# A change to a kernel

A Trainium2 kernel in raw Bass. Each change is traced through the code before it is run; then its result is given, and at the end why.

## The inputs

From the reference program:

~~~python
D_MODEL = 1024
BATCH = 1
SEQ = 256
DEPTH = 2
N_A_LAYERS = DEPTH // 2
N_B_LAYERS = DEPTH - N_A_LAYERS
N_DENSE_LAYERS = (DEPTH + 1) // 2
N_MOE_LAYERS = DEPTH // 2
N_META = 16
RG_BLOCK_WIDTH = 128
D_RNN = (4 * D_MODEL // 3) // RG_BLOCK_WIDTH * RG_BLOCK_WIDTH
N_RG_BLOCKS = D_RNN // RG_BLOCK_WIDTH
CONV_WIDTH = 4
RG_C = 8.0
N_HEADS = D_MODEL // 64
QK_NOPE = 64
QK_ROPE = 32
V_HEAD = 64
KV_LORA = D_MODEL // 4
Q_LORA = 3 * D_MODEL // 8
ROPE_THETA = 10000.0
Q_BLOCK = 128
D_FF = 3 * D_MODEL
N_EXPERTS = 8
TOP_K = 2
E_FF = 7 * D_MODEL // 2
RMS_EPS = 1e-6
kernel_name = "yoco_rglru_mla_moe_hybrid"
~~~

The reference program's inputs, by name, type and shape:

~~~text
x: float32 [1, 256, 1024]
meta_tokens: float32 [16, 1024]
a_pre_norm: float32 [1, 1024]
a_w_in: float32 [1, 1024, 2560]
a_conv_w: float32 [1, 4, 1280]
a_conv_b: float32 [1, 1280]
a_gate_a_w: float32 [1, 10, 128, 128]
a_gate_a_b: float32 [1, 1280]
a_gate_x_w: float32 [1, 10, 128, 128]
a_gate_x_b: float32 [1, 1280]
a_lambda: float32 [1, 1280]
a_w_out: float32 [1, 1280, 1024]
a_post_norm: float32 [1, 1024]
kv_norm: float32 [1024]
kv_w_dkv: float32 [1024, 288]
kv_latent_norm: float32 [256]
kv_w_ukv: float32 [256, 2048]
b_pre_norm: float32 [1, 1024]
b_w_dq: float32 [1, 1024, 384]
b_q_norm: float32 [1, 384]
b_w_uq: float32 [1, 384, 1536]
b_w_o: float32 [1, 1024, 1024]
b_post_norm: float32 [1, 1024]
f_pre_norm: float32 [1, 1024]
f_w_gate_up: float32 [1, 1024, 6144]
f_w_down: float32 [1, 3072, 1024]
f_post_norm: float32 [1, 1024]
m_pre_norm: float32 [1, 1024]
m_router_w: float32 [1, 1024, 8]
m_router_b: float32 [1, 8]
m_w_gate_up: float32 [1, 8, 1024, 7168]
m_w_down: float32 [1, 8, 3584, 1024]
m_post_norm: float32 [1, 1024]
~~~

## The kernel

This version passes the check below. Parts that the changes do not touch are left out, as marked.

~~~python
from contextlib import ExitStack
import numpy as np
import concourse.bass as bass
from concourse import mybir
ALU = mybir.AluOpType
ACT = mybir.ActivationFunctionType
F32 = mybir.dt.float32
F32R = mybir.dt.float32r
I32 = mybir.dt.int32
AX_X = mybir.AxisListType.X
P = 128
D = 1024
KD = D // P
META, SEQ = 16, 256
T = META + SEQ
XB = [(0, 128), (128, 128), (256, 16)]
# ... lines 17 to 21 left out
ALL, REAL = slice(0, T), slice(META, T)
RNN = 1280
RB = RNN // P
HB = RB // 2
CONV = 4
HEADS, NOPE, ROPE, VD = 16, 64, 32, 64
QK = NOPE + ROPE
# ... lines 29 to 33 left out
EF = 3584
NT = 512
UT = EF // NT
# ... lines 37 to 39 left out
RAW, SPLIT = 6, 3
LAG = 2
BANKS = 6
# ... lines 43 to 49 left out
NPARAM = _n
CONST = {}
_n = 0
for _name, _w in (("ident", P), ("ones", P), ("tri", P), ("iota", P), ("valid", NB), ("expert", 3 * NE),
                  ("mask0", META + 128), ("mask1", T), ("cos", T), ("sin", T)):
    CONST[_name] = (_n, _n + _w)
# ... lines 56 to 63 stand in the diff
        plan += [("f_gate", j, KD * 256), ("f_up", j, KD * 256)]
    plan += [("f_down", j, KD * 256) for j in range(12)]
    plan += [("dkv", 0, KD * LORA), ("dkr", 0, KD * ROPE), ("dq", 0, KD * 256), ("dq", 1, KD * 128)]
    plan += [("ukv", j, KL * D) for j in range(2)]
    plan += [("uq", j, KQ * 4 * QK) for j in range(4)]
    plan += [("b_out", j, KD * 256) for j in range(4)]
    return plan
PLAN = chunk_plan()
CH = {(name, j): n for n, (name, j, _) in enumerate(PLAN)}
# ... lines 73 to 82 stand in the diff
    plan += [("f_down", m, "A") for m in range(KD)] + [("ckv", m, "A") for m in range(KL)] + [("krope", 0, "V")]
    plan += [("cq", m, "A") for m in range(KQ)]
    for half in range(2):
        plan += [("kn", 4 * half + m, "A") for m in range(4)] + [("v", (b, half), "A") for b in range(3)]
    def queries(g):
        return [("qn", 2 * g, "A"), ("qn", 2 * g + 1, "A"), ("qro", g, "V"), ("qsw", g, "V")]
    plan += queries(0)
# ... lines 90 to 95 left out
    plan += [("pt", h, "A") for h in range(HEADS - LAG, HEADS)]
    plan += [("b_out", m, "A") for m in range(KD)]
    return plan
TILES = tile_plan()
TN = {(name, j): n for n, (name, j, _) in enumerate(TILES)}
EMPTIED = [sum(x[2] == TILES[n][2] for x in TILES[:n + 1]) for n in range(len(TILES))]
NORMS = [("a", KD), ("ao", KD), ("f", KD), ("fo", KD), ("b", KD), ("ckv", KL), ("cq", KQ), ("bo", KD)]
# ... lines 103 to 114 stand in the diff
        d = dst[:, 0:k * 3 * ROPE].rearrange("p (k n) -> p k n", k=k)
        h = ROPE // 2
        return [(d[:, :, 0:h], s[:, :, h:ROPE]), (d[:, :, h:ROPE], s[:, :, 0:h]),
                (d[:, :, ROPE:2 * ROPE], s), (d[:, :, 2 * ROPE:3 * ROPE], s)]
    if name == "uq":
        s = src[:, 0:k * 4 * QK].rearrange("p (k h n) -> p k h n", k=k, h=4)
# ... lines 121 to 135 left out
def yoco_kernel(nc, w, params, consts, gain_rows, x_tok, out):
    with ExitStack() as ctx:
        def sb(name, shape, dt=F32, stack=None):
            return (stack or ctx).enter_context(nc.sbuf_tensor(name, shape, dt))
        def sem(name):
            return ctx.enter_context(nc.semaphore(name))
# ... lines 142 to 144 left out
        par = sb("par", [P, NPARAM])
        con = sb("con", [P, NCONST])
        small = sb("small", [P, 256])
# ... lines 148 to 150 left out
        def pr(name, c=None):
            a, b = PARAM[name]
            return par[:, a:b] if c is None else par[:, a + c:a + c + 1]
# ... lines 154 to 156 left out
        ident, ones, eps = cn("ident"), cn("ones"), pr("eps")
        body = ExitStack()
        hT = sb("hT", [P, KD, T], stack=body)
        rstd = sb("rstd", [P, 2, T], stack=body)
        u_hi = sb("u_hi", [P, KD, T], F32R, stack=body)
        u_lo = sb("u_lo", [P, KD, T], F32R, stack=body)
        mix_sq = sb("mix_sq", [P, 2 * KD, T], stack=body)
# ... lines 164 to 176 stand in the diff
            f_silu = sb("f_silu", [P, 2, T], stack=ph)
            f_h = sb("f_h", [P, 4, T], stack=ph)
            hid_hi = sb("hid_hi", [P, KF, T], F32R, stack=ph)
            hid_lo = sb("hid_lo", [P, KF, T], F32R, stack=ph)
        with ExitStack() as ph:
            qT_odd = sb("qT_odd", [QK, 4, SEQ], stack=ph)
# ... lines 183 to 215 left out
        y_exp = sb("y_exp", [P, D])
        sel = sb("sel", [P, NB, P], F32R)
        selT = sb("selT", [P, NB, P])
        grow = sb("grow", [P, D])
        rbias = sb("rbias", [P, NE])
        rt = sb("rt", [P, 10, 3 * NE])[:, :, 0:NB * NE]
# ... lines 222 to 228 stand in the diff
        sq_ready, root_taken, norm_f32, act_hi, act_lo, res_scaled, res_done = (
            sem("sq_ready"), sem("root_taken"), sem("norm_f32"), sem("act_hi"), sem("act_lo"), sem("res_scaled"),
# ... lines 231 to 239 stand in the diff
        krope_done, krope_copied, qrope_done = sem("krope_done"), sem("krope_copied"), sem("qrope_done")
        exp_done, prob_done = sem("exp_done"), sem("prob_done")
        gw_done, rstd_t = sem("gw_done"), sem("h_std_done")
        h_lo_done, logit_in, logit_exp, assigned = (
            sem("h_lo_done"), sem("logit_in"), sem("logit_exp"), sem("assigned"))
        rounds_ready = sem("rounds_ready")
        h_tok_done = sem("h_tok_done")
        sel_done, x_hi_done, x_lo_done, selT_done, gate_done = (
            sem("sel_done"), sem("x_hi_done"), sem("x_lo_done"), sem("selT_done"), sem("gate_done"))
        silu_done, eh_done, eh_hi_done, eh_lo_done = (
            sem("silu_done"), sem("eh_done"), sem("eh_hi_done"), sem("eh_lo_done"))
        y_done, added = sem("y_done"), sem("added")
        h_hi_done, xs_done = sem("h_hi_done"), sem("xs_done")
        mrs_done = sem("mrs_done")
        loop_step = sem("loop_step")
        fin_sum, fin_std, fin_done, out_written = (
            sem("fin_sum"), sem("fin_std"), sem("fin_done"), sem("out_written"))
# ... lines 257 to 262 stand in the diff
        w_in, w_ao, w_gu, w_dn = (rows(w[n][0]) for n in ("a_w_in", "a_w_out", "f_w_gate_up", "f_w_down"))
        w_dq, w_uq, w_bo = (rows(w[n][0]) for n in ("b_w_dq", "b_w_uq", "b_w_o"))
        w_dkv, w_ukv = rows(w["kv_w_dkv"]), rows(w["kv_w_ukv"])
        ga, gx = (w[n][0].rearrange("n c d -> c n d") for n in ("a_gate_a_w", "a_gate_x_w"))
        def source(name, j):
# ... lines 268 to 274 stand in the diff
                "f_down": lambda: w_dn[:, KD * (j % 3):KD * (j % 3) + KD, 256 * (j // 3):256 * (j // 3) + 256],
                "dkv": lambda: w_dkv[:, :, 0:LORA],
                "dkr": lambda: w_dkv[:, :, LORA:LORA + ROPE],
                "dq": lambda: w_dq[:, :, 256 * j:min(256 * j + 256, QLORA)],
                "ukv": lambda: w_ukv[:, :, D * j:D * j + D],
# ... lines 280 to 292 left out
        def _(pe):
            count = [0]
            def mark(ins, *keys):
                ins.then_inc(pe_done, 1)
                count[0] += 1
                for key in keys:
# ... lines 299 to 305 stand in the diff
                n = CH[(name, j)]
                pe.wait_ge(lo_done, n + 1)
                return split_views(n, w_hi), split_views(n, w_lo)
            def product(o, a, b, start, stop):
                nc.tensor.matmul(o, a[0], b[0], start=start, stop=False)
                nc.tensor.matmul(o, a[0], b[1], start=False, stop=False)
                return nc.tensor.matmul(o, a[1], b[0], start=False, stop=stop)
            def columns_tile(name, m, wc, c0, act, kn, width=P, *keys, need=None, ready=None, at=ALL):
                ps = bank_of(name, m)
                for k in range(kn):
                    if need:
                        pe.wait_ge(act_lo, PART[need] + k + 1)
                    if ready:
                        pe.wait_ge(ready, k + 1)
                    last = product(ps[0:width, at], [x[:, k, c0:c0 + width] for x in wc],
                                   [x[:, k, at] for x in act], k == 0, k == kn - 1)
                mark(last, ("tile", TN[(name, m)]), *keys)
            def sum_block(name, src, k):
# ... lines 324 to 326 left out
                if k == kn - 1:
                    mark(last, ("sum", name))
            def sum_taken(name):
                for k in range(KD):
                    pe.wait_ge(sq_ready, SQ[name] + k + 1)
                    sum_block(name, sq[:, k, :], k)
            def sum_emptied(name, tile, m, src):
# ... lines 334 to 361 stand in the diff
                    columns_tile("y", m, wc, P * (m % 2), u, KD, P, *([("chunk", CH[("y", j)])] if m % 2 else []))
            for m in range(KD):
                columns_tile("a_out", m, chunk("a_out", m), 0, (xc_hi, xc_lo), RB, P, ("chunk", CH[("a_out", m)]),
                             ready=None if m else z_lo)
# ... lines 366 to 371 stand in the diff
                    wc = chunk(key, j)
                    for m in (2 * j, 2 * j + 1):
                        columns_tile(name, m, wc, P * (m % 2), u, KD, P, *([("chunk", CH[(key, j)])] if m % 2 else []),
                                     need="f" if (name, m) == ("f_g", 0) else None)
            for q in range(KD // 2):
                ps = [bank_of("f_down", 2 * q + i) for i in range(2)]
                for r in range(3):
                    wc = chunk("f_down", 3 * q + r)
# ... lines 380 to 397 left out
            wc = chunk("dkv", 0)
            for m in range(KL):
                columns_tile("ckv", m, wc, P * m, u, KD, P, *([("chunk", CH[("dkv", 0)])] if m else []),
                             need=None if m else "kv")
# ... lines 402 to 410 left out
            pe.wait_ge(act_lo, PART["ckv"] + KL)
            for half in range(2):
                wc = chunk("ukv", half)
# ... lines 414 to 448 left out
            def queries(g):
                wc = chunk("uq", g)
                for i, (name, m) in enumerate((("qn", 2 * g), ("qn", 2 * g + 1), ("qro", g), ("qsw", g))):
                    columns_tile(name, m, wc, P * i, (cq_hi, cq_lo), KQ, P, *([("chunk", CH[("uq", g)])] if i == 3 else []),
                                 at=REAL)
# ... lines 454 to 471 left out
            for j in range(4):
                wc = chunk("b_out", j)
                for m in (2 * j, 2 * j + 1):
                    columns_tile("b_out", m, wc, P * (m % 2), u, KD, P, *([("chunk", CH[("b_out", j)])] if m % 2 else []),
                                 need=None if m else "o", at=REAL)
# ... lines 477 to 540 left out
            def expert(it):
# ... lines 542 to 557 left out
                for j in range(UT):
                    if j >= 2:
                        pe.wait_ge(eh_done, it * UT + (j - 1))
                    for g in range(2):
                        ps = banks[2 * (j % 2) + g]
                        for kh in range(2):
                            c = 4 * j + 2 * g + kh
                            wc = echunk(c)
# ... lines 566 to 580 left out
                for d in range(KE // 2):
                    wc = echunk(4 * UT + d)
# ... lines 583 to 621 left out
        def at(eng, *key):
            eng.wait_ge(pe_done, step[key if len(key) > 1 else key[0]])
        def at_tile(eng, name, j):
            at(eng, "tile", TN[(name, j)])
            return banks[TN[(name, j)] % BANKS]
        def at_expert(eng, it, *key):
            eng.wait_ge(pe_done, it * step["per_expert"] + step[("e",) + key])
        def at_last(eng, rounds, i):
            eng.wait_ge(pe_done, rounds * (NE * step["per_expert"]) + (step[("last_scattered", i)] - step["per_expert"]))
        def slot_free(eng, n):
            if n >= SPLIT:
                at(eng, "chunk", n - SPLIT)
        def slot_free_in_loop(eng, it, c):
            if c >= SPLIT:
                at_expert(eng, it, "chunk", c - SPLIT)
            else:
# ... lines 638 to 648 stand in the diff
                sp.dma_start(raw[n % RAW][:, 0:cols].rearrange("p (k n) -> p k n", k=src.shape[1]), src)\
                    .then_inc(landed[n % RAW], 16)
            def expert_loads(it, e, chunks=EC):
                up = w["m_w_gate_up"][0, bass.ds(e, 1)].rearrange("a (k p) n -> p (a k) n", p=P)
                dn = w["m_w_down"][0, bass.ds(e, 1)].rearrange("a (k p) n -> p (a k) n", p=P)
                for c in range(chunks):
                    slot = (NC0 + c) % RAW
                    sp.wait_ge(lo_done, it * EC + (NC0 + c - RAW + 1))
                    if c < 4 * UT:
                        j, g, kh = c // 4, c // 2 % 2, c % 2
                        src = up[:, 4 * kh:4 * kh + 4, EF * g + NT * j:EF * g + NT * j + NT]
                    else:
                        f = 2 * (c - 4 * UT)
                        src = dn[:, f:f + 2, :]
# ... lines 663 to 666 left out
            sp.wait_ge(rounds_ready, 1)
            rounds = sp.value_load(rounds_i[0:1, 0:1], min_val=1, max_val=NB)
            with sp.If(rounds > 1):
                with sp.Fori(1, rounds) as r:
                    with sp.Fori(0, NE) as e:
                        expert_loads(r * NE + e, e)
            expert_loads(rounds * NE, 0, 2)
            for b in range(NB):
                sp.wait_ge(fin_done, b + 1)
                sp.dma_start(out[P * b:P * b + P, :], y_acc[:, b, :]).then_inc(out_written, 16)
# ... lines 677 to 682 stand in the diff
            nc.gpsimd.memset(s_mask[:], 0.0).then_inc(pool_step, 1)
            pool.wait_ge(pool_step, 1)
            nc.gpsimd.tensor_copy(s_mask[:, 0:P], stair)
# ... lines 686 to 694 left out
            for half in range(2):
                pool.wait_ge(krope_copied, half + 1)
                pool.wait_ge(emptied["A"], EMPTIED[TN[("kn", 4 * half + 3)]])
# ... lines 698 to 700 left out
            pool.dma_start(grow[:], gain_rows[0:1, 0:D].to_broadcast([P, D])).then_inc(in_rows, 16)
            pool.dma_start(rbias[:], gain_rows[0:1, D:D + NE].to_broadcast([P, NE])).then_inc(in_rows, 16)
# ... lines 703 to 707 left out
            for b in range(NB):
                pool.wait_ge(h_hi_done, b + 1)
                nc.gpsimd.tensor_tensor(h_tlo[:, b, :], h_tok[:, b, :], h_thi[:, b, :].bitcast(F32),
                                        ALU.subtract).then_inc(h_lo_done, 1)
        @block.scalar
        def _(act):
            issued = [0]
            def ahead(n):
                while issued[0] <= min(n, NC0 - 1):
                    c = issued[0]
                    name, j, cols = PLAN[c]
                    act.wait_ge(landed[c % RAW], 16 * (c // RAW + 1))
                    slot_free(act, c)
                    src, dst = raw[c % RAW][:, 0:cols], w_hi[c % SPLIT]
                    dst = dst[:, 0:cols] if name not in ("dkr", "uq") else dst[:, :]
                    for d, s in pieces(name, source(name, j).shape[1], src, dst):
                        last = nc.scalar.copy(d, s)
                    last.then_inc(hi_done, 1)
                    issued[0] += 1
            def empty(name, j, dst, func=ACT.Copy, rows=None, **kw):
                ps = at_tile(act, name, j)
                nc.scalar.activation(dst, ps[rows or slice(0, P), 0:dst.shape[-1]], func, **kw)\
                    .then_inc(emptied["A"], 1)
            def empty_squared(name, m, dst, square, at=ALL):
                ps = at_tile(act, name, m)
                nc.scalar.activation(dst, ps[:, at], ACT.Copy)
                nc.scalar.activation(square, ps[:, at], ACT.Square).then_inc(emptied["A"], 1)
            def squares(after, n, at=ALL):
                for k in range(KD):
                    act.wait_ge(after, n + k + 1)
                    nc.scalar.activation(sq[:, k, at], hT[:, k, at], ACT.Square).then_inc(sq_ready, 1)
            def root(name):
                i, kn = NORM[name], NORMS[NORM[name]][1]
                at(act, "sum", name)
                c = WIDE.get(name, ALL)
                nc.scalar.activation(rstd[:, i % 2, c], banks[6 + i % 2][:, c], ACT.Sqrt, bias=eps,
                                     scale=1.0 / (kn * P)).then_inc(root_taken, 1)
            def rounded(name, dst, src, kn, at=ALL):
                for k in range(kn):
                    act.wait_ge(norm_f32, NORMED[name] + k + 1)
                    nc.scalar.copy(dst[:, k, at], src[:, k, at]).then_inc(act_hi, 1)
            primed = [0]
            def prime(func):
# ... lines 751 to 795 stand in the diff
                if m0 == 8:
                    ahead(CH[("a_out", 1)])
                    take_y(4)
                y = xr_gy[:, m0:m1, 0:T]
                act.wait_ge(emptied["A"], EMPTIED[TN[("y", m1 - 1)]])
                nc.scalar.activation(y, y, ACT.Gelu_apprx_tanh).then_inc(gelu_done, 1)
            for m in range(RB):
                act.wait_ge(z_f32, m + 1)
                nc.scalar.copy(xc_hi[:, m, :], xc[:, m, :]).then_inc(z_hi, 1)
# ... lines 805 to 813 left out
            def f_round(m):
                act.wait_ge(emptied["V"], EMPTIED[TN[("f_u", m)]])
                nc.scalar.copy(hid_hi[:, m, :], f_h[:, m % 4, :]).then_inc(fhi_done, 1)
            for j in range(KF // 2):
                ahead(CH[("f_gate", j)] + 2)
                for m in (2 * j, 2 * j + 1):
                    if m >= 2:
                        act.wait_ge(emptied["V"], EMPTIED[TN[("f_u", m - 2)]])
# ... lines 822 to 877 left out
            for h in range(HEADS + LAG + 2):
                if h < HEADS:
                    act.wait_ge(emptied["V"], EMPTIED[TN[("s", h)]])
                    for b in range(NB):
                        c, _, kn = SC[b]
                        i = 3 * (h % 3) + b
                        last = nc.scalar.activation(s_sb[:, h % 3, c:c + kn], s_sb[:, h % 3, c:c + kn], ACT.Exp,
                                                    bias=nbias[:, i:i + 1], scale=-1.0, accum_out=rsum[:, i:i + 1])
# ... lines 886 to 925 left out
            def take_x():
                for k in range(KD):
                    last = nc.scalar.activation(x_hi[:, k, :], banks[2 + k // 4][:, P * (k % 4):P * (k % 4) + P], ACT.Copy,
                                                scale=pr("m_pre", k))
# ... lines 930 to 939 left out
            def expert(it):
                for c in range(EC):
                    split(it, c + 2, lambda: slot_free_in_loop(act, it, c + 2))
                    if c % 4 == 0 and 1 <= c // 4 <= UT:
# ... lines 944 to 947 left out
                        nc.scalar.activation(e_silu[:], banks[2 * (j % 2)][:, :], ACT.Silu,
                                             scale=cur[:, 7:8]).then_inc(silu_done, 1)
# ... lines 950 to 967 left out
                for n in range(2):
                    nc.scalar.activation(y_exp[:, NT * n:NT * n + NT], banks[4 + n][:, :], ACT.Copy,
                                         scale=cur[:, 6:7]).then_inc(y_done, 1)
# ... lines 971 to 984 left out
        def _(dve):
            issued = [0]
            steps = [0]
            def link(ins):
                ins.then_inc(dve_step, 1)
                steps[0] += 1
                dve.wait_ge(dve_step, steps[0])
            def ahead(n):
                while issued[0] <= min(n, NC0 - 1):
                    c = issued[0]
                    name, j, cols = PLAN[c]
                    dve.wait_ge(hi_done, c + 1)
                    k = source(name, j).shape[1]
                    full = name in ("dkr", "uq")
                    src, hi, lo = raw[c % RAW][:, 0:cols], w_hi[c % SPLIT][:], w_lo[c % SPLIT][:]
                    if not full:
                        hi, lo = hi[:, 0:cols], lo[:, 0:cols]
                    for (d, s), (h, _) in zip(pieces(name, k, src, lo), pieces(name, k, src, hi.bitcast(F32))):
                        last = nc.vector.tensor_tensor(d, s, h, ALU.subtract)
                    last.then_inc(lo_done, 1)
                    issued[0] += 1
            def reciprocal_of_root(name):
                i = NORM[name]
                dve.wait_ge(root_taken, i + 1)
                c = WIDE.get(name, ALL)
                link(nc.vector.reciprocal(rstd[:, i % 2, c], rstd[:, i % 2, c]))
                return rstd[:, i % 2, :]
# ... lines 1012 to 1014 left out
            def normalise(parts, r):
                blocks = [(p, k) for p in parts for k in range(p[6])]
                for i in range(len(blocks) + 2):
                    if i < len(blocks):
                        (name, lo, hi, dst, src, gain, _, at), k = blocks[i]
                        scaled_at(dst, src, gain, k, r, at).then_inc(norm_f32, 1)
                    if i >= 2:
                        (name, lo, hi, dst, src, gain, _, at), k = blocks[i - 2]
                        dve.wait_ge(act_hi, PART[name] + k + 1)
                        nc.vector.tensor_tensor(lo[:, k, at], dst[:, k, at], hi[:, k, at].bitcast(F32),
                                                ALU.subtract).then_inc(act_lo, 1)
            def residual(name, gain):
                c = WIDE.get(name, ALL)
                r = reciprocal_of_root(name)
                for k in range(KD + 1):
                    if k < KD:
                        scaled_at(mix, mix, gain, k, r, c).then_inc(res_scaled, 1)
                    if k:
                        dve.wait_ge(res_scaled, RES[name] + k)
                        nc.vector.tensor_tensor(hT[:, k - 1, c], hT[:, k - 1, c], mix[:, k - 1, c], ALU.add)\
                            .then_inc(res_done, 1)
# ... lines 1036 to 1115 stand in the diff
                dve.wait_ge(gelu_done, g + 1)
                for m in range(m0, m1):
                    nc.vector.tensor_tensor(xc[:, m, :], xc[:, m, :], xr_gy[:, m, 0:T], ALU.mult).then_inc(z_f32, 1)
                if m0 == 0:
                    ahead(CH[("a_out", 1)])
            for m in range(RB):
# ... lines 1122 to 1132 left out
            for j in range(KF // 2):
                ahead(CH[("f_gate", j)] + 2)
                ahead(CH[("f_up", j)] + 2)
                for m in (2 * j, 2 * j + 1):
                    ps = at_tile(dve, "f_u", m)
                    dve.wait_ge(emptied["A"], EMPTIED[TN[("f_g", m)]])
                    if m >= 4:
                        dve.wait_ge(flo_done, m - 3)
                    nc.vector.tensor_tensor(f_h[:, m % 4, :], ps[:, 0:T], f_silu[:, m % 2, :], ALU.mult)\
                        .then_inc(emptied["V"], 1)
# ... lines 1143 to 1159 left out
            ins = nc.vector.tensor_tensor(k_temp[NOPE:QK, :], ps[0:ROPE, 0:T], cn("sin")[0:ROPE, :], ALU.mult)
            ins.then_inc(emptied["V"], 1)
# ... lines 1162 to 1384 left out
    for b, (t0, n) in enumerate(TB):
        width = CONST[f"mask{b}"][1] - CONST[f"mask{b}"][0]
        put(f"mask{b}", np.where(np.arange(width)[None, :] <= t0 + np.arange(P)[:, None], 0.0, -1.0e30))
    half = ROPE // 2
# ... lines 1389 to 1399 left out
    params = np.zeros((P, NPARAM), np.float32)
    def put(name, v):
        params[:, PARAM[name][0]:PARAM[name][1]] = v
    for name, key in _VECTORS.items():
# ... lines 1404 to 1418 left out
~~~

## The check

Each version is built for the chip and then run in the instruction-level simulator with its race detector on. The run must end, and the outputs must be finite and agree with the reference within bounds. A version can fail by a data race, a semaphore race, a deadlock, NaN or inf, wrong values, a read of memory that it has not written, or a refusal by the build. The simulator fills memory that was never written with NaN and refuses most reads of bytes that still belong to an earlier tile. The race detector takes semaphore waits and drains, with what follows from them, as order. Queue order serves between TensorE's matmuls and transposes, except in the row-tile case below; on another engine it does not order a compute instruction's write after an earlier compute instruction's read, whatever the distance. It also counts as data races, when nothing orders them, two engines on one PSUM bank and 32-partition quadrant, reads included; two matmuls from different row tiles of one tiling mode into one bank and quadrant; and two Pool instructions in which different Q7 cores both read or both write the same 16 partitions, the cores being counted from each operand's start partition. A wait on an engine's compute instruction covers its earlier compute instructions. Most reads of SBUF or PSUM bytes last written under another tensor's name are refused, padding included.

## Change 1, to the kernel above

~~~diff
--- before.py
+++ after.py
@@ -56,8 +56,9 @@
     _n += _w
 NCONST = _n
 def chunk_plan():
-    plan = [("xr", j, KD * 256) for j in range(RB // 2)]
-    plan += [("y", 0, KD * 256), ("ga", 0, RB * P), ("gx", 0, RB * P)]
+    plan = [("xr", j, KD * 256) for j in range(4)]
+    plan += [("ga", 0, HB * P), ("gx", 0, HB * P), ("xr", 4, KD * 256)]
+    plan += [("y", 0, KD * 256), ("ga", 1, HB * P), ("gx", 1, HB * P)]
     plan += [("y", j, KD * 256) for j in range(1, RB // 2)]
     plan += [("a_out", j, RB * P) for j in range(KD)]
     for j in range(KF // 2):
@@ -73,10 +74,14 @@
 NC0 = len(PLAN)
 EC = 4 * UT + KE // 2
 assert EC % RAW == 0 and EC % SPLIT == 0
+TURNED = ((), (0, 1, 2), (3, 4, 5), (6, 7))
 def tile_plan():
-    plan = [("hT", c, "V") for c in range(KD)]
-    plan += [("xr", m, "A") for m in range(RB)]
-    plan += [("y", 0, "A"), ("y", 1, "A")] + [(g, m, "A") for m in range(RB) for g in ("r", "i")]
+    plan = [("uT", c, "L") for c in range(KD)]
+    def gates(half):
+        return [(g, m, "A") for m in range(half * HB, half * HB + HB) for g in ("r", "i")]
+    for j in range(4):
+        plan += [("xr", 2 * j, "A"), ("xr", 2 * j + 1, "A")] + [("hT", c, "A") for c in TURNED[j]]
+    plan += gates(0) + [("xr", 8, "A"), ("xr", 9, "A"), ("y", 0, "A"), ("y", 1, "A")] + gates(1)
     plan += [("y", m, "A") for m in range(2, RB)] + [("a_out", m, "A") for m in range(KD)]
     for j in range(KF // 2):
         plan += [("f_g", 2 * j, "A"), ("f_g", 2 * j + 1, "A"), ("f_u", 2 * j, "V"), ("f_u", 2 * j + 1, "V")]
@@ -103,12 +108,12 @@
 NORM = {name: i for i, (name, _) in enumerate(NORMS)}
 PARTS = [("a", KD), ("f", KD), ("kv", KD), ("b", KD), ("ckv", KL), ("cq", KQ), ("o", KD)]
 PART = {name: sum(k for _, k in PARTS[:i]) for i, (name, _) in enumerate(PARTS)}
-NORMED = PART
+NORMED = {name: n - KD for name, n in PART.items()}
 WIDE = {"cq": REAL, "bo": REAL}
 SCATTER = (2, 6, 10, 14)
 GELUS = [(0, 8), (8, RB)]
 RES = {"ao": 0, "fo": KD, "bo": 2 * KD}
-SQ = {"a": 0, "f": KD, "b": 2 * KD, "m": 3 * KD}
+SQ = {"f": 0, "b": KD, "m": 2 * KD}
 def pieces(name, k, src, dst):
     if name == "dkr":
         s = src[:, 0:k * ROPE].rearrange("p (k n) -> p k n", k=k)
@@ -164,13 +169,14 @@
         mix = mix_sq[:, 0:KD, :]
         sq = mix_sq[:, KD:2 * KD, :]
         with ExitStack() as ph:
-            x_in = sb("x_in", [P, 3, D], stack=ph)
+            x_norm = sb("x_norm", [P, 3, D], stack=ph)
         with ExitStack() as ph:
             xr_gy = sb("xr_gy", [P, RB, T + CONV - 1], stack=ph)
             xc = sb("xc", [P, RB, T], stack=ph)
             xc_hi = sb("xc_hi", [P, RB, T], F32R, stack=ph)
             xc_lo = sb("xc_lo", [P, RB, T], F32R, stack=ph)
             ig = sb("ig", [P, RB, T], stack=ph)
+        x_in = mix_sq.rearrange("p k n -> p (k n)")[:, 0:3 * D].rearrange("p (b n) -> p b n", b=3)
         r_la = mix_sq[:, 0:RB, :]
         th = mix_sq[:, RB:RB + HB, :]
         with ExitStack() as ph:
@@ -222,7 +228,9 @@
         rounds_i = sb("rounds_i", [1, 1], I32)
         landed = [sem(f"landed{i}") for i in range(RAW)]
         hi_done, lo_done = sem("hi_done"), sem("lo_done")
-        in_const, in_par, in_x, in_rows = sem("in_const"), sem("in_par"), sem("in_x"), sem("in_rows")
+        in_const, in_par, in_rows, in_ident = sem("in_const"), sem("in_par"), sem("in_rows"), sem("in_ident")
+        in_x = [sem(f"in_x{b}") for b in range(3)]
+        x_sum, x_root, x_scaled = sem("x_sum"), sem("x_root"), [sem(f"x_scaled{b}") for b in range(3)]
         pe_done = sem("pe_done")
         emptied = {"A": sem("emptied_by_act"), "V": sem("emptied_by_dve")}
         dve_step = sem("dve_step")
@@ -231,9 +239,10 @@
             sem("res_done"))
         conv_done, xc_hi_done, xc_lo_done = sem("conv_done"), sem("xc_hi_done"), sem("xc_lo_done")
         lam_abs, lam_exp = sem("lam_abs"), sem("lam_exp")
-        loga_ready, a_ready, root_in, root_done, scan_done = (
-            sem("loga_ready"), sem("a_ready"), sem("root_in"), sem("root_done"), sem("scan_done"))
+        a_ready, root_in, root_done, scan_done = (
+            sem("a_ready"), sem("root_in"), sem("root_done"), sem("scan_done"))
         mask_done, pool_step, pads_zeroed = sem("mask_done"), sem("pool_step"), sem("pads_zeroed")
+        pool_link, c8_done, lam_ratio, th_used = sem("pool_link"), sem("c8_done"), sem("lam_ratio"), sem("th_used")
         gated, gelu_done = sem("gated"), sem("gelu_done")
         z_f32, z_hi, z_lo = sem("z_f32"), sem("z_hi"), sem("z_lo")
         fhi_done, flo_done = sem("fhi_done"), sem("flo_done")
@@ -257,6 +266,8 @@
         c8 = small[:, 0:RB]
         lt = [small[:, 16 * k + 16:16 * k + 16 + RB] for k in range(6)]
         nbias, rsum, rcp = (small[:, 112 + 16 * k:112 + 16 * k + 9] for k in range(3))
+        x_ss, x_rs = small[:, 196:199], small[:, 200:203]
+        x_zeroed = sem("x_zeroed")
         mss, mrs = small[:, 192:192 + NB], small[:, 208:208 + NB]
         def rows(a):
             return a.rearrange("(k p) n -> p k n", p=P)
@@ -268,7 +279,7 @@
             return {
                 "xr": lambda: w_in[:, :, RNN + 256 * j:RNN + 256 * j + 256],
                 "y": lambda: w_in[:, :, 256 * j:256 * j + 256],
-                "ga": lambda: ga, "gx": lambda: gx,
+                "ga": lambda: ga[:, HB * j:HB * j + HB, :], "gx": lambda: gx[:, HB * j:HB * j + HB, :],
                 "a_out": lambda: w_ao[:, :, P * j:P * j + P],
                 "f_gate": lambda: w_gu[:, :, 256 * j:256 * j + 256],
                 "f_up": lambda: w_gu[:, :, FF + 256 * j:FF + 256 * j + 256],
@@ -299,7 +310,9 @@
                     step[key] = count[0]
             def bank_of(name, j):
                 n = TN[(name, j)]
-                if n >= BANKS:
+                if n >= BANKS and TILES[n - BANKS][2] == "L":
+                    pe.wait_ge(act_lo, EMPTIED[n - BANKS])
+                elif n >= BANKS:
                     pe.wait_ge(emptied[TILES[n - BANKS][2]], EMPTIED[n - BANKS])
                 return banks[n % BANKS]
             def chunk(name, j):
@@ -334,28 +347,38 @@
                 pe.wait_ge(emptied["A"], EMPTIED[TN[(tile, m)]])
                 sum_block(name, src, m)
             u = (u_hi, u_lo)
-            pe.wait_ge(in_const, 16)
-            pe.wait_ge(in_x, 48)
+            def turn_tokens(name, src, c):
+                ps = bank_of(name, c)
+                for b, (t0, n) in enumerate(XB):
+                    last = nc.tensor.transpose(ps[:, t0:t0 + n], src[0:n, b, c * P:(c + 1) * P], ident[0:n, 0:n])
+                mark(last, ("tile", TN[(name, c)]))
+            pe.wait_ge(in_ident, 16)
+            for b in range(3):
+                pe.wait_ge(x_scaled[b], 1)
             for c in range(KD):
-                ps = bank_of("hT", c)
-                for b, (t0, n) in enumerate(XB):
-                    last = nc.tensor.transpose(ps[:, t0:t0 + n], x_in[0:n, b, c * P:(c + 1) * P], ident[0:n, 0:n])
-                mark(last, ("tile", TN[("hT", c)]))
-            sum_taken("a")
-            for j in range(RB // 2):
-                wc = chunk("xr", j)
+                turn_tokens("uT", x_norm, c)
+            def two_tiles(name, j, need=None):
+                wc = chunk(name, j)
                 for m in (2 * j, 2 * j + 1):
-                    columns_tile("xr", m, wc, P * (m % 2), u, KD, P, *([("chunk", CH[("xr", j)])] if m % 2 else []),
-                                 need=None if m else "a")
-            for m in range(2):
-                columns_tile("y", m, chunk("y", 0), P * m, u, KD, P, *([("chunk", CH[("y", 0)])] if m else []))
-            wa, wx = chunk("ga", 0), chunk("gx", 0)
-            for m in range(RB):
-                pe.wait_ge(xc_lo_done, m + 1)
-                for name, wc, key in (("r", wa, "ga"), ("i", wx, "gx")):
-                    ps = bank_of(name, m)
-                    last = product(ps[:, 0:T], [x[:, m, :] for x in wc], (xc_hi[:, m, :], xc_lo[:, m, :]), True, True)
-                    mark(last, ("tile", TN[(name, m)]), *([("chunk", CH[(key, 0)])] if m == RB - 1 else []))
+                    columns_tile(name, m, wc, P * (m % 2), u, KD, P, *([("chunk", CH[(name, j)])] if m % 2 else []),
+                                 need=None if m else need)
+            def gates(half):
+                wa, wx = chunk("ga", half), chunk("gx", half)
+                for m in range(half * HB, half * HB + HB):
+                    pe.wait_ge(xc_lo_done, m + 1)
+                    for name, wc, key in (("r", wa, "ga"), ("i", wx, "gx")):
+                        ps = bank_of(name, m)
+                        last = product(ps[:, 0:T], [x[:, m % HB, :] for x in wc], (xc_hi[:, m, :], xc_lo[:, m, :]), True, True)
+                        mark(last, ("tile", TN[(name, m)]),
+                             *([("chunk", CH[(key, half)])] if m % HB == HB - 1 else []))
+            for j in range(4):
+                two_tiles("xr", j, "a")
+                for c in TURNED[j]:
+                    turn_tokens("hT", x_in, c)
+            gates(0)
+            two_tiles("xr", 4)
+            two_tiles("y", 0)
+            gates(1)
             for j in range(1, RB // 2):
                 wc = chunk("y", j)
                 for m in (2 * j, 2 * j + 1):
@@ -366,6 +389,7 @@
                 if m:
                     sum_emptied("ao", "a_out", m - 1, sq[:, m - 1, :])
             sum_emptied("ao", "a_out", KD - 1, sq[:, KD - 1, :])
+            pe.wait_ge(in_const, 16)
             sum_taken("f")
             for j in range(KF // 2):
                 for name, key in (("f_g", "f_gate"), ("f_u", "f_up")):
@@ -638,11 +662,13 @@
                 eng.wait_ge(pe_done, it * step["per_expert"] + (step[("e", "chunk", EC + c - SPLIT)] - step["per_expert"]))
         @block.sync
         def _(sp):
-            sp.dma_start(con[:], consts).then_inc(in_const, 16)
+            sp.dma_start(par[:], params).then_inc(in_par, 16)
             for b, (t0, n) in enumerate(XB):
-                sp.dma_start(x_in[0:n, b, :], x_tok[t0:t0 + n, :]).then_inc(in_x, 16)
-            sp.dma_start(par[:], params).then_inc(in_par, 16)
+                sp.dma_start(x_in[0:n, b, :], x_tok[t0:t0 + n, :]).then_inc(in_x[b], 16)
+            sp.dma_start(con[:, 0:2 * P], consts[:, 0:2 * P]).then_inc(in_ident, 16)
             for n, (name, j, cols) in enumerate(PLAN):
+                if n == RAW:
+                    sp.dma_start(con[:, 2 * P:], consts[:, 2 * P:]).then_inc(in_const, 16)
                 if n >= RAW:
                     sp.wait_ge(lo_done, n - RAW + 1)
                 src = source(name, j)
@@ -677,6 +703,29 @@
             sp.wait_ge(out_written, 16 * NB)
         @block.gpsimd
         def _(pool):
+            steps = [0]
+            def link(ins):
+                ins.then_inc(pool_link, 1)
+                steps[0] += 1
+                pool.wait_ge(pool_link, steps[0])
+            pool.wait_ge(in_par, 16)
+            pool.wait_ge(dve_step, 2)
+            link(nc.gpsimd.tensor_scalar(lt[0], pr("lam"), -1.0, 0.0, ALU.mult, ALU.max))
+            link(nc.gpsimd.tensor_scalar(lt[1], lt[0], 2.0, None, ALU.mult))
+            nc.gpsimd.tensor_tensor(lt[1], lt[1], pr("lam"), ALU.add).then_inc(lam_abs, 1)
+            pool.wait_ge(lam_ratio, 1)
+            link(nc.gpsimd.tensor_tensor(lt[3], lt[2], lt[3], ALU.mult))
+            link(nc.gpsimd.tensor_tensor(lt[4], lt[3], lt[3], ALU.mult))
+            link(nc.gpsimd.tensor_scalar(lt[5], lt[4], 1.0 / 19, None, ALU.mult))
+            for d in (17, 15, 13, 11, 9, 7, 5, 3):
+                link(nc.gpsimd.tensor_scalar(lt[5], lt[5], 1.0 / d, None, ALU.add))
+                link(nc.gpsimd.tensor_tensor(lt[5], lt[5], lt[4], ALU.mult))
+            link(nc.gpsimd.tensor_scalar(lt[5], lt[5], 1.0, None, ALU.add))
+            link(nc.gpsimd.tensor_tensor(lt[5], lt[5], lt[3], ALU.mult))
+            link(nc.gpsimd.tensor_scalar(lt[0], lt[0], -8.0, None, ALU.mult))
+            link(nc.gpsimd.tensor_scalar(lt[5], lt[5], -16.0, None, ALU.mult))
+            nc.gpsimd.tensor_tensor(c8, lt[5], lt[0], ALU.add).then_inc(c8_done, 1)
+            pool.wait_ge(c8_done, 1)
             pool.wait_ge(pads_zeroed, 1)
             stair = cn("mask0")[:, META:META + P]
             nc.gpsimd.memset(v_meta[:], 0.0)
@@ -751,45 +800,78 @@
                 c = 230 + primed[0]
                 nc.scalar.activation(small[0:1, c:c + 1], eps[0:1, :], func)
                 primed[0] += 1
-            ahead(1)
-            squares(emptied["V"], 0)
+            act.wait_ge(in_par, 16)
+            act.wait_ge(x_zeroed, 1)
+            prime(ACT.Sqrt)
+            for b in (0, 2):
+                n = XB[b][1]
+                act.wait_ge(in_x[b], 16)
+                nc.scalar.activation(x_norm[0:n, b, :], x_in[0:n, b, :], ACT.Square, accum_out=x_ss[0:n, b:b + 1])\
+                    .then_inc(x_sum, 1)
+            act.wait_ge(x_sum, 3)
+            nc.scalar.activation(x_rs, x_ss, ACT.Sqrt, bias=eps, scale=1.0 / D).then_inc(root_taken, 1)
+            act.wait_ge(x_root, 1)
+            nc.scalar.activation(x_norm[:, 1, :], x_in[:, 1, :], ACT.Copy, scale=x_rs[:, 1:2]).then_inc(x_scaled[1], 1)
+            ahead(0)
+            for c in range(KD):
+                ps = at_tile(act, "uT", c)
+                nc.scalar.activation(u_hi[:, c, :], ps[:, 0:T], ACT.Copy, scale=pr("a_pre", c)).then_inc(act_hi, 1)
             ahead(2)
-            act.wait_ge(in_par, 16)
-            root("a")
-            rounded("a", u_hi, sq, KD)
             act.wait_ge(lam_abs, 1)
             nc.scalar.activation(lt[2], lt[1], ACT.Exp, scale=-1.0).then_inc(lam_exp, 1)
-            for j in range(RB // 2):
-                ahead(CH[("xr", j)] + 2)
+            def take_xr(j):
                 for m in (2 * j, 2 * j + 1):
-                    empty("xr", m, xr_gy[:, m, CONV - 1:])
-                for m in range(2 * j - 2, 2 * j) if j else ():
+                    ps = at_tile(act, "xr", m)
+                    nc.scalar.activation(xc[:, m, :], ps[:, 0:T], ACT.Identity, bias=pr("conv_b", m),
+                                         scale=pr("conv_w", RB * (CONV - 1) + m))
+                    nc.scalar.copy(xr_gy[:, m, CONV - 1:], ps[:, 0:T]).then_inc(emptied["A"], 1)
+            def round_conv(j):
+                for m in (2 * j, 2 * j + 1):
                     act.wait_ge(conv_done, m + 1)
                     nc.scalar.copy(xc_hi[:, m, :], xc[:, m, :]).then_inc(xc_hi_done, 1)
-            ahead(CH[("gx", 0)])
-            for m in (RB - 2, RB - 1):
-                act.wait_ge(conv_done, m + 1)
-                nc.scalar.copy(xc_hi[:, m, :], xc[:, m, :]).then_inc(xc_hi_done, 1)
-            prime(ACT.Sigmoid)
             def take_y(j):
                 for m in (2 * j, 2 * j + 1):
                     empty("y", m, xr_gy[:, m, 0:T])
-            take_y(0)
-            ahead(CH[("y", 1)])
-            for m in range(RB):
-                empty("r", m, r_la[:, m, :], ACT.Sigmoid, bias=pr("ga_b", m))
-                empty("i", m, ig[:, m, :], ACT.Sigmoid, bias=pr("gx_b", m))
-            for half in range(2):
-                act.wait_ge(loga_ready, half + 1)
+            def take_gates(half):
+                act.wait_ge(c8_done, 1)
+                for m in range(half * HB, half * HB + HB):
+                    empty("r", m, r_la[:, m, :], ACT.Sigmoid, bias=pr("ga_b", m))
+                    empty("i", m, ig[:, m, :], ACT.Sigmoid, bias=pr("gx_b", m))
+            def decay(half):
                 if half:
-                    act.wait_ge(scan_done, 1)
-                a = r_la[:, half * HB:half * HB + HB, :]
-                nc.scalar.activation(th, a, ACT.Tanh)
-                nc.scalar.activation(a, a, ACT.Exp).then_inc(a_ready, 1)
-                ahead(CH[("y", half + 2)])
-                take_y(half + 1)
+                    act.wait_ge(th_used, 1)
+                for m in range(half * HB, half * HB + HB):
+                    nc.scalar.activation(th[:, m % HB, :], r_la[:, m, :], ACT.Tanh, scale=c8[:, m:m + 1])
+                for m in range(half * HB, half * HB + HB):
+                    last = nc.scalar.activation(r_la[:, m, :], r_la[:, m, :], ACT.Exp, scale=c8[:, m:m + 1])
+                last.then_inc(a_ready, 1)
+            def roots(half):
                 act.wait_ge(root_in, half + 1)
                 nc.scalar.activation(th, th, ACT.Sqrt, scale=-1.0).then_inc(root_done, 1)
+            for j in range(4):
+                ahead(CH[("xr", j)] + 2)
+                take_xr(j)
+                for c in TURNED[j]:
+                    empty("hT", c, hT[:, c, :])
+                if j:
+                    round_conv(j - 1)
+            prime(ACT.Sigmoid)
+            round_conv(3)
+            take_gates(0)
+            ahead(CH[("xr", 4)] + 2)
+            decay(0)
+            take_xr(4)
+            roots(0)
+            round_conv(4)
+            take_y(0)
+            prime(ACT.Sigmoid)
+            take_gates(1)
+            ahead(CH[("y", 2)])
+            decay(1)
+            take_y(1)
+            ahead(CH[("y", 3)])
+            roots(1)
+            take_y(2)
             ahead(CH[("y", 4)])
             take_y(3)
             for m0, m1 in GELUS:
@@ -1036,80 +1118,86 @@
                 dve.wait_ge(res_done, RES[name] + KD)
             link(nc.vector.memset(small[:], 0.0))
             link(nc.vector.memset(rsum, 1.0))
+            nc.vector.memset(x_ss, 1.0).then_inc(x_zeroed, 1)
+            dve.wait_ge(x_zeroed, 1)
+            dve.wait_ge(in_x[1], 16)
+            nc.vector.tensor_tensor_reduce(x_norm[:, 1, :], x_in[:, 1, :], x_in[:, 1, :], 1.0, 0.0, ALU.mult, ALU.add,
+                                           x_ss[:, 1:2]).then_inc(x_sum, 1)
+            dve.wait_ge(root_taken, 1)
+            nc.vector.reciprocal(x_rs, x_rs).then_inc(x_root, 1)
+            dve.wait_ge(x_root, 1)
+            for b in (0, 2):
+                n = XB[b][1]
+                nc.vector.tensor_scalar(x_norm[0:n, b, :], x_in[0:n, b, :], x_rs[0:n, b:b + 1], None, ALU.mult)\
+                    .then_inc(x_scaled[b], 1)
+            ahead(0)
             for c in range(KD):
-                ps = at_tile(dve, "hT", c)
-                nc.vector.tensor_copy(hT[:, c, :], ps[:, 0:T]).then_inc(emptied["V"], 1)
+                ps = at_tile(dve, "uT", c)
+                dve.wait_ge(act_hi, c + 1)
+                nc.vector.scalar_tensor_tensor(out=u_lo[:, c, :], in0=ps[:, 0:T], scalar=pr("a_pre", c),
+                                               in1=u_hi[:, c, :].bitcast(F32), op0=ALU.mult, op1=ALU.subtract)                    .then_inc(act_lo, 1)
             link(nc.vector.memset(xr_gy[:, :, 0:CONV - 1], 0.0))
             ahead(1)
             dve.wait_ge(in_par, 16)
-            link(nc.vector.tensor_scalar(lt[0], pr("lam"), -1.0, None, ALU.mult))
-            nc.vector.tensor_tensor(lt[1], pr("lam"), lt[0], ALU.max).then_inc(lam_abs, 1)
-            normalise([("a", u_lo, u_hi, sq, hT, "a_pre", KD, ALL)], reciprocal_of_root("a"))
             ahead(2)
-            def softplus():
-                dve.wait_ge(lam_exp, 1)
-                link(nc.vector.tensor_scalar(lt[3], lt[2], 2.0, None, ALU.add))
-                link(nc.vector.reciprocal(lt[3], lt[3]))
-                link(nc.vector.tensor_tensor(lt[3], lt[2], lt[3], ALU.mult))
-                link(nc.vector.tensor_tensor(lt[4], lt[3], lt[3], ALU.mult))
-                link(nc.vector.tensor_scalar(lt[5], lt[4], 1.0 / 19, None, ALU.mult))
-                for d in (17, 15, 13, 11, 9, 7, 5, 3):
-                    link(nc.vector.scalar_tensor_tensor(out=lt[5], in0=lt[5], scalar=1.0 / d, in1=lt[4],
-                                                        op0=ALU.add, op1=ALU.mult))
-                link(nc.vector.scalar_tensor_tensor(out=lt[5], in0=lt[5], scalar=1.0, in1=lt[3],
-                                                    op0=ALU.add, op1=ALU.mult))
-                link(nc.vector.tensor_scalar(lt[0], lt[0], 0.0, None, ALU.max))
-                link(nc.vector.scalar_tensor_tensor(out=c8, in0=lt[5], scalar=2.0, in1=lt[0],
-                                                    op0=ALU.mult, op1=ALU.add))
-                link(nc.vector.tensor_scalar(c8, c8, -8.0, None, ALU.mult))
+            dve.wait_ge(lam_exp, 1)
+            link(nc.vector.tensor_scalar(lt[3], lt[2], 2.0, None, ALU.add))
+            nc.vector.reciprocal(lt[3], lt[3]).then_inc(lam_ratio, 1)
             def conv(m):
                 dve.wait_ge(emptied["A"], EMPTIED[TN[("xr", m)]])
-                link(nc.vector.tensor_scalar(xc[:, m, :], xr_gy[:, m, 0:T], pr("conv_w", m), pr("conv_b", m),
-                                             ALU.mult, ALU.add))
-                for k in range(1, CONV):
+                for k in range(CONV - 1):
                     ins = nc.vector.scalar_tensor_tensor(out=xc[:, m, :], in0=xr_gy[:, m, k:k + T],
                                                          scalar=pr("conv_w", RB * k + m), in1=xc[:, m, :],
                                                          op0=ALU.mult, op1=ALU.add)
-                    if k < CONV - 1:
+                    if k < CONV - 2:
                         link(ins)
                 ins.then_inc(conv_done, 1)
             def conv_low(m):
                 dve.wait_ge(xc_hi_done, m + 1)
                 nc.vector.tensor_tensor(xc_lo[:, m, :], xc[:, m, :], xc_hi[:, m, :].bitcast(F32), ALU.subtract)\
                     .then_inc(xc_lo_done, 1)
-            for j in range(RB // 2):
+            def gate_input(half):
+                hs = slice(half * HB, half * HB + HB)
+                dve.wait_ge(emptied["A"], EMPTIED[TN[("i", half * HB + HB - 1)]])
+                nc.vector.tensor_tensor(ig[:, hs, :], ig[:, hs, :], xc[:, hs, :], ALU.mult).then_inc(gated, 1)
+                dve.wait_ge(gated, half + 1)
+            def root_input(half):
+                hs = slice(half * HB, half * HB + HB)
+                dve.wait_ge(a_ready, half + 1)
+                link(nc.vector.tensor_tensor(xc[:, hs, :], r_la[:, hs, :], r_la[:, hs, :], ALU.mult))
+                nc.vector.scalar_tensor_tensor(out=th, in0=xc[:, hs, :], scalar=1.0, in1=th, op0=ALU.add,
+                                               op1=ALU.mult).then_inc(root_in, 1)
+            def scan(half):
+                hs = slice(half * HB, half * HB + HB)
+                dve.wait_ge(root_done, half + 1)
+                nc.vector.tensor_tensor(ig[:, hs, :], ig[:, hs, :], th, ALU.mult).then_inc(th_used, 1)
+                dve.wait_ge(th_used, half + 1)
+                for i in range(half * HB, half * HB + HB):
+                    last = nc.vector.tensor_tensor_scan(xc[:, i, :], r_la[:, i, :], ig[:, i, :], 0.0,
+                                                        ALU.mult, ALU.add)
+                last.then_inc(scan_done, 1)
+            for j in range(4):
                 ahead(CH[("xr", j)] + 2)
                 conv(2 * j)
                 conv(2 * j + 1)
                 if j:
                     conv_low(2 * j - 2)
                     conv_low(2 * j - 1)
-            ahead(CH[("gx", 0)])
-            conv_low(RB - 2)
-            conv_low(RB - 1)
-            softplus()
-            ahead(CH[("y", 1)])
-            for half in range(2):
-                hs = slice(half * HB, half * HB + HB)
-                dve.wait_ge(emptied["A"], EMPTIED[TN[("i", half * HB + HB - 1)]])
-                nc.vector.tensor_tensor(r_la[:, hs, :], r_la[:, hs, :], c8[:, hs, None].to_broadcast([P, HB, T]),
-                                        ALU.mult).then_inc(loga_ready, 1)
-                nc.vector.tensor_tensor(ig[:, hs, :], ig[:, hs, :], xc[:, hs, :], ALU.mult).then_inc(gated, 1)
-            for half in range(2):
-                hs = slice(half * HB, half * HB + HB)
-                if half == 0:
-                    dve.wait_ge(gated, 2)
-                dve.wait_ge(a_ready, half + 1)
-                link(nc.vector.tensor_tensor(xc[:, hs, :], r_la[:, hs, :], r_la[:, hs, :], ALU.mult))
-                nc.vector.scalar_tensor_tensor(out=th, in0=xc[:, hs, :], scalar=1.0, in1=th, op0=ALU.add,
-                                               op1=ALU.mult).then_inc(root_in, 1)
-                ahead(CH[("y", half + 2)])
-                dve.wait_ge(root_done, half + 1)
-                link(nc.vector.tensor_tensor(ig[:, hs, :], ig[:, hs, :], th, ALU.mult))
-                for i in range(half * HB, half * HB + HB):
-                    last = nc.vector.tensor_tensor_scan(xc[:, i, :], r_la[:, i, :], ig[:, i, :], 0.0,
-                                                        ALU.mult, ALU.add)
-                last.then_inc(scan_done, 1)
+            conv_low(6)
+            conv_low(7)
+            ahead(CH[("xr", 4)] + 2)
+            gate_input(0)
+            conv(8)
+            conv(9)
+            root_input(0)
+            conv_low(8)
+            conv_low(9)
+            scan(0)
+            ahead(CH[("y", 2)])
+            gate_input(1)
+            root_input(1)
+            ahead(CH[("y", 3)])
+            scan(1)
             ahead(CH[("y", 4)])
             dve.wait_ge(scan_done, 2)
             for g, (m0, m1) in enumerate(GELUS):
~~~

### Trace

1. The hunks in order.
- chunk_plan: `xr` is cut to 4, `ga`/`gx` are halved (HB*P columns), `xr` 4 is moved behind them, and `y` 0 follows.
- tile_plan: `uT` tiles with emptier "L", `hT` turned between `xr` pairs, gates in two halves.
- NORMED loses KD; SQ loses "a".
- `x_norm` gets a phase tensor; `x_in` becomes a view of `mix_sq`.
- New semaphores in_ident, in_x[b], x_sum, x_root, x_scaled, pool_link, c8_done, lam_ratio, th_used, x_zeroed; loga_ready goes.
- `x_ss`, `x_rs` in `small`; halved gate sources.
- PE: `bank_of` with "L", turns, gates(0), xr 4, y 0, gates(1), and a later in_const wait.
- SP: order of loads, `con` in two pieces.
- Pool: the softplus series.
- ACT and DVE: token norm, `uT` evacuation, conv started on ACT, halved recurrence.

2. Chunk numbers: xr0..xr3 = 0..3, ga0 = 4, gx0 = 5, xr4 = 6, y0 = 7, ga1 = 8, gx1 = 9, y1 = 10, y2 = 11, y3 = 12, y4 = 13, a_out0 = 14. Tile numbers: uT 0..7, xr0,1 = 8,9, xr2,3 = 10,11, hT0..2 = 12..14, xr4,5 = 15,16, hT3..5 = 17..19, xr6,7 = 20,21, hT6,7 = 22,23, gates(0) = 24..33, xr8,9 = 34,35, y0,1 = 36,37, gates(1) = 38..47.

3. Token norm. Is `x_ss` written before the Sqrt reads all of it? The DVE memset to 1.0 increments x_zeroed, for which ACT and DVE both wait. The Squares of b = 0, 2 and the DVE reduce of b = 1 make x_sum 3, and `act.wait_ge(x_sum, 3)` covers all three. root_taken reaches 1, the reciprocal gives x_root 1, then both scalers run. PE waits for all three x_scaled. Columns 196..198 and 200..202 of `small` miss mss (from 192), mrs (from 208) and rcp (144..152), as NB is 2 on the printed blocks. This part is ordered.

4. Aliasing. `x_in` takes 3072 of the 4352 elements of `mix_sq`, which covers r_la and part of th. First overwrite: take_gates(0) writes r_la after a wait on tile 24, and the PE's hT turns (up to tile 23) precede that tile in its program order. The tensor's name is `mix_sq` in each case. `x_norm` overlaps the recurrence phase: the DVE pad memset of `xr_gy` follows `at_tile(dve, "uT", 7)`, hence the last turn of `x_norm`. ACT's first xc write waits for tile 8. Both close.

5. "L" tiles. uT6 goes to bank 0 and waits act_lo >= 1; xr0 (tile 8) is in bank 2 and waits act_lo >= 3. The DVE subtraction reads a bank only after act_hi c+1, so ACT and DVE do not meet there. After this act_hi and act_lo stand at 8 = PART["f"], norm_f32 and sq_ready at 0 = NORMED["f"] = SQ["f"]. The counts agree.

6. Pool series. lt0 = max(-lam, 0); lt1 = 2*lt0 + lam = |lam|; ACT gives exp(-|lam|); DVE gives 1/(lt2+2), lam_ratio; Pool ends with c8 = -16*lt5 - 8*lt0, the former -8*(2*lt5 + lt0). Each dependent Pool step is linked, and `pool.wait_ge(dve_step, 2)` puts the first write after the memsets. All operands are SBUF, from partition 0. Values and order hold.

7. Constants. ident and ones are the first 2*P columns, and PE waits in_ident before either. The rest lands under in_const, and PE waits for that before `sum_taken("f")`. Where pads_zeroed is incremented is left out, so the Pool's read of mask0 cannot be closed on the printed lines.

8. Recurrence data. conv now starts from ACT's Identity with tap 3 and adds taps 0, 1, 2 with links between. gate_input waits `gated`, scan waits root_done and then th_used, decay(1) waits th_used 1 before it rewrites th. In decay(0) the Tanh reads r_la that ACT's own Sigmoid wrote. Is there a wait? `ahead(8)` waits for chunk 5, the mark of i4 (tile 33), whose bank wait covers only tiles up to 27, so r0 and r1. For r2..r4 only queue order and a distance of eight or more instructions remain (the rest of the gates, at least three split copies, earlier Tanhs). The Trainium skill's Vector engine page tells of stale same-engine reads between adjacent instructions; it gives no such measurement at this distance on ACT. The place stays a possible race.

9. Can the weight splits keep up? `ahead(n)` issues chunks while `issued[0] <= n`, so up to n inclusive. First trips: ACT ahead(0), ahead(2); j = 1 ahead(3) needs chunk 0 done; j = 2 ahead(4) needs chunk 1; j = 3 ahead(5) needs chunk 2. Chunk 2 is xr4,5, tiles 15 and 16, whose banks need tiles 9 and 10, emptied at j = 0 and 1. gates(0) needs `chunk("gx", 0)`, lo_done >= 6: ACT and DVE both did ahead(5). It runs.

10. Second half. ACT calls `ahead(CH[("xr", 4)] + 2)` = ahead(8), which issues chunks 6, 7, 8: xr4, y0, ga1. Then decay(0), take_xr(4) (needs lo_done 7), roots(0), round_conv(4), take_y(0) (lo_done 8), prime, `take_gates(1)`. No `ahead` stands between. After `act.wait_ge(c8_done, 1)` it comes to `empty("r", 5, ...)`, a wait on the pe_done of tile 38.

On PE, gates(1) begins with `wa, wx = chunk("ga", 1), chunk("gx", 1)`. The second does `pe.wait_ge(lo_done, n + 1)` with n = 9, so lo_done >= 10. lo_done 10 needs the DVE split of chunk 9, which waits `hi_done >= 10`.

hi_done stands at 9 after ahead(8). The next ACT call is `ahead(CH[("y", 2)])` = ahead(11), printed after `take_gates(1)`. So ACT waits for tile 38, PE waits for lo_done 10, and lo_done 10 waits for an ACT copy queued behind that very wait. Does the DVE help? Its own calls are ahead(8) and then ahead(11) after scan(0); there it waits hi_done 10 as well. Nothing else increments hi_done or lo_done for chunk 9. The first half escaped because gx0 = 5 = CH[xr3]+2, while y0 stands between xr4 and ga1 and pushes gx1 one past the lookahead.

11. Remaining places. The y tiles overwrite `xr_gy` rows after conv_done for them, through round_conv. SP keeps raw slots by lo_done n-5, so it stalls behind chunk 9 too, and adds no second cause.

12. Weighing. The cycle of step 10 closes on every schedule from fully printed lines: ACT at tile r5, PE at lo_done 10, DVE at hi_done 10. The same-engine read of step 8 comes earlier in time but is only possible. The forecast is that the run does not end: a deadlock at the second half of the gates.

Verdict before the run: it deadlocks (chance of passing: 3 in 100).

### Result

The version failed with a data race.

~~~text
RaceCondition: Single-core race (core 0)
READ(mix_sq) without proper synchronization with prior op WRITE(mix_sq) which is Activation instruction #58, but this READ is only synchronized with Activation instructions through #57.
Prior Instruction I-5780 : ACT Activation wait:S[pe_done]>=29 out=[dt.float32@mix_sq_set+544:[[4352, 128], [1, 272]]] in=[dt.float32@bank4_set:[[512, 128], [1, 272]], dt.float32@par_set+60:[[214, 128], [1, 1]], 1, 0] func=ActivationFunctionType.Sigmoid  update:S[emptied_by_act]++1
Current Instruction I-5802 : ACT Activation out=[dt.float32@mix_sq_set+3264:[[4352, 128], [1, 272]]] in=[dt.float32@mix_sq_set+544:[[4352, 128], [1, 272]], 0, dt.float32@small_set+2:[[256, 128], [1, 1]], 0] func=ActivationFunctionType.Tanh 
~~~

## Trying a fix

Step 8 found this race. Activation #58 is the Sigmoid of r2 (offset 544 = 2*272, tile 28). The unsynchronised read is the Tanh of `decay(0)` at m = 2. Coverage through #57 matches the tile 27 bound. Step 10's deadlock stands behind it and needs chunk 9 split before `take_gates(1)`.

~~~diff
--- before.py
+++ after.py
@@ -244,4 +244,5 @@
         mask_done, pool_step, pads_zeroed = sem("mask_done"), sem("pool_step"), sem("pads_zeroed")
         pool_link, c8_done, lam_ratio, th_used = sem("pool_link"), sem("c8_done"), sem("lam_ratio"), sem("th_used")
+        tanh_done = sem("tanh_done")
         gated, gelu_done = sem("gated"), sem("gelu_done")
         z_f32, z_hi, z_lo = sem("z_f32"), sem("z_hi"), sem("z_lo")
@@ -728,4 +729,5 @@
             pool.wait_ge(c8_done, 1)
             pool.wait_ge(pads_zeroed, 1)
+            pool.wait_ge(in_const, 16)
             stair = cn("mask0")[:, META:META + P]
             nc.gpsimd.memset(v_meta[:], 0.0)
@@ -839,8 +841,11 @@
                     empty("i", m, ig[:, m, :], ACT.Sigmoid, bias=pr("gx_b", m))
             def decay(half):
+                act.wait_ge(emptied["A"], EMPTIED[TN[("i", half * HB + HB - 1)]])
                 if half:
                     act.wait_ge(th_used, 1)
                 for m in range(half * HB, half * HB + HB):
-                    nc.scalar.activation(th[:, m % HB, :], r_la[:, m, :], ACT.Tanh, scale=c8[:, m:m + 1])
+                    last = nc.scalar.activation(th[:, m % HB, :], r_la[:, m, :], ACT.Tanh, scale=c8[:, m:m + 1])
+                last.then_inc(tanh_done, 1)
+                act.wait_ge(tanh_done, half + 1)
                 for m in range(half * HB, half * HB + HB):
                     last = nc.scalar.activation(r_la[:, m, :], r_la[:, m, :], ACT.Exp, scale=c8[:, m:m + 1])
@@ -866,4 +871,5 @@
             take_y(0)
             prime(ACT.Sigmoid)
+            ahead(CH[("gx", 1)])
             take_gates(1)
             ahead(CH[("y", 2)])
~~~

The wait on the last `i` of each half covers every Sigmoid before its Tanh, and `tanh_done` puts the in-place Exp after the Tanh reads. ACT now splits chunk 9 once chunk 6 is used at tile 35; DVE follows in `ahead(11)`, so PE gets lo_done 10. The Pool's `in_const` wait orders the mask read. All waits count increments issued earlier. The main risk is a further race in lines left out, since the run had reached only the first half. Chance of passing: 70 in 100.

The patched version passed the check.

The run confirms the simulator's check only; the patched version was not run on a chip. The wait in `decay` cures the race, and `ahead(CH[("gx", 1)])` breaks the cycle by placing chunk 9's split ahead of the second gates. `tanh_done` orders the in-place Exp after the Tanh reads, which queue order on ACT does not do by the stated rule; the passing kernel nevertheless ran Tanh and in-place Exp without such a wait. The Pool's `in_const` wait guards against left-out lines, and no run shows its need.

## Why change 1 failed

By the check's stated rule, waits and drains give order, and queue order serves only between TensorE's matmuls and transposes, except in the row-tile case, so ACT's own queue gives no cover to a read of what ACT wrote.

In the passing kernel DVE multiplied `r_la` by `c8` after waiting on `emptied["A"]`, and ACT did `act.wait_ge(loga_ready, half + 1)`. The change moved `c8` into `scale=` and dropped that handoff.

Harm on a chip is unclear: the Trainium skill's Vector engine page measures stale same-engine reads at close range, and says one intervening DVE operation removes them. Here at least eight ACT instructions lie between.

The deadlock behind it has its own rule: an engine must not wait for a tile before it issues every split of its own that PE waits for ahead of that tile.

The trace in hindsight. Step 8 found the place and the boundary, then called it "a possible race" because of distance. It judged by chip timing. The check's rule already made the failure certain. Step 12 then ranked the deadlock first, although it admitted that the read "comes earlier in time": `decay(0)` is issued before `take_gates(1)`.

The cycle of step 10 follows from the code, but the race stopped the run, so the deadlock itself was never seen. The patched version does not have it: `ahead(CH[("gx", 1)])` precedes `take_gates(1)` on ACT. DVE needs no new call, since its `ahead(CH[("y", 2)])` after `scan(0)` splits chunk 9 without waiting for any tile of the second gates.

To carry over. When a change removes another engine's step between a write and a read on one engine other than TensorE, find the semaphore wait or drain that still covers the last write. Under this check, distance on that engine's queue does not replace it, and a race met earlier outranks a later deadlock.
